# A change to a kernel

A Trainium2 kernel in raw Bass. Each change is traced through the code before it is run; then its result is given, and at the end why.

## The inputs

From the reference program:

~~~python
D_MODEL = 1024
BATCH = 1
SEQ = 256
DEPTH = 2
ROPE_THETA = 10000.0
EPS = 1e-6
LN_EPS = 1e-5
MLA_H = 8
MLA_NOPE = 64
MLA_ROPE = 32
MLA_V = 64
Q_LORA = 256
KV_LORA = 128
ATTN_BLOCK = 128
GDN_H = 4
GDN_DK = 128
GDN_DV = 128
CONV_W = 4
GDN_CHUNK = 64
ML_H = 4
ML_DK = 64
ML_DV = 128
ML_CHUNK = 64
SWA_H = 8
SWA_KV = 2
SWA_D = 64
WINDOW = 128
N_EXPERTS = 64
N_GROUPS = 8
TOPK_GROUPS = 4
TOP_K = 8
D_EXPERT = 256
D_SHARED = 256
ROUTED_SCALE = 2.5
DISPATCH_BLOCK = 128
DN_ALPHA = (2 * DEPTH) ** 0.25
DN_BETA = (8 * DEPTH) ** -0.25
EV_SIZES = (Q_LORA, KV_LORA + MLA_ROPE, GDN_H * GDN_DK, GDN_H * GDN_DK, GDN_H * GDN_DV, GDN_H, GDN_H, GDN_H * GDN_DV)
OD_SIZES = (ML_H * ML_DK, ML_H * ML_DK, ML_H * ML_DV, ML_H, ML_H, ML_H * ML_DV, SWA_H * SWA_D, SWA_KV * SWA_D, SWA_KV * SWA_D)
EV_IN = sum(EV_SIZES)
OD_IN = sum(OD_SIZES)
EV_MIX = MLA_H * MLA_V + GDN_H * GDN_DV
OD_MIX = ML_H * ML_DV + SWA_H * SWA_D
kernel_name = "hybrid_mla_gdn_mlstm_swa_moe_deepnorm"
~~~

The reference program's inputs, by name, type and shape:

~~~text
x: float32 [1, 256, 1024]
positions: int32 [1, 256]
ev_w_in: float32 [1, 1024, 2472]
mla_q_norm: float32 [1, 256]
mla_w_qb: float32 [1, 256, 768]
mla_kv_norm: float32 [1, 128]
mla_w_kvb: float32 [1, 128, 1024]
gdn_conv: float32 [1, 4, 1536]
gdn_a_log: float32 [1, 4]
gdn_dt_bias: float32 [1, 4]
gdn_norm: float32 [1, 128]
ev_w_out: float32 [1, 1024, 1024]
od_w_in: float32 [1, 1024, 2312]
mlstm_b_i: float32 [1, 4]
mlstm_b_f: float32 [1, 4]
mlstm_norm: float32 [1, 512]
swa_sinks: float32 [1, 8]
od_w_out: float32 [1, 1024, 1024]
ln1_g: float32 [2, 1024]
ln1_b: float32 [2, 1024]
router_w: float32 [2, 1024, 64]
router_b: float32 [2, 64]
moe_w_gate: float32 [2, 64, 1024, 256]
moe_w_up: float32 [2, 64, 1024, 256]
moe_w_down: float32 [2, 64, 256, 1024]
shared_w_gate: float32 [2, 1024, 256]
shared_w_up: float32 [2, 1024, 256]
shared_w_down: float32 [2, 256, 1024]
ln2_g: float32 [2, 1024]
ln2_b: float32 [2, 1024]
~~~

## The kernel

This version passes the check below. Parts that the changes do not touch are left out, as marked.

~~~python
from contextlib import ExitStack
import numpy as np
import concourse.bass as bass
from concourse import mybir
F32 = mybir.dt.float32
BF16 = mybir.dt.bfloat16
F32R = mybir.dt.float32r
I32 = mybir.dt.int32
ALU = mybir.AluOpType
ACT = mybir.ActivationFunctionType
AX = mybir.AxisListType
P = 128
D = 1024
S = 256
NT = S // P
KD = D // P
HALF = KD // 2
BANK = 512
# ... lines 19 to 23 left out
FE = 256
KF = FE // P
CAPACITY = 32
SLOTS = NT * CAPACITY
# ... lines 28 to 30 left out
SHARED_OFFSET = 204736
# ... lines 32 to 37 left out
ALPHA = float(4 ** 0.25)
# ... lines 39 to 44 left out
MLA_H, MLA_N, MLA_R, MLA_V = 8, 64, 32, 64
MLA_QK = MLA_N + MLA_R
Q_LORA, KV_LORA = 256, 128
GH, GD = 4, 128
HALF_T = P // 2
CONV_W = 4
LH, LK, LV = 4, 64, 128
WH, WKV, WD = 8, 2, 64
# ... lines 53 to 70 left out
def zeroed(nc, made):
    numbers = sorted(sem.num for sem in made.values())
    first = numbers[0]
    for i, n in enumerate(numbers):
        if i + 1 == len(numbers) or numbers[i + 1] != n + 1:
            nc.gpsimd.sem_clear(range(first, n + 1))
            first = numbers[i + 1] if i + 1 < len(numbers) else 0
# ... lines 78 to 89 left out
def persistent(ctx, nc):
# ... lines 91 to 101 left out
    k.cos = sb("rope_cos", [P, NT, MLA_R // 2 + WD // 2])
    k.sin = sb("rope_sin", [P, NT, MLA_R // 2 + WD // 2])
# ... lines 104 to 111 left out
    k.gate_bias = sb("mlstm_gate_bias", [LH, 2])
    k.ident = sb("identity", [P, P])
# ... lines 114 to 119 left out
    k.psum = ctx.enter_context(nc.psum_tensor("psum", [P, 8, BANK], F32))
# ... lines 121 to 123 left out
def constants_vector(nc, k, s):
    nc.vector.memset(k.ident[:], 0.0)
# ... lines 126 to 132 left out
    nc.vector.memset(k.eps[:, 1:2], float(np.pi / 2)).then_inc(s.zeros, 1)
def constants_gpsimd(nc, k, s, pool):
    step = Chain(pool, s.constants)
# ... lines 136 to 139 left out
    pool.wait_ge(s.zeros, 1)
    step(nc.gpsimd.affine_select(out=k.ident[:], in_=k.ident[:], pattern=[[-1, P]],
                                 compare_op=ALU.not_equal, fill=1.0, base=0, channel_multiplier=1))
    step(nc.gpsimd.tensor_copy(k.ident_bf[:], k.ident[:]))
    step(nc.gpsimd.affine_select(out=k.before_bf[:], in_=k.ones_bf[:], pattern=[[1, P]],
                                 compare_op=ALU.is_gt, fill=0.0, base=0, channel_multiplier=-1))
    step(nc.gpsimd.affine_select(out=k.upto[:], in_=k.ones[:], pattern=[[1, P]],
                                 compare_op=ALU.is_ge, fill=0.0, base=0, channel_multiplier=-1))
    step(nc.gpsimd.affine_select(out=k.no_later[:, P:2 * P], in_=k.no_later[:, P:2 * P], pattern=[[-1, P]],
                                 compare_op=ALU.is_ge, fill=NEG, base=0, channel_multiplier=1))
    step(nc.gpsimd.affine_select(out=k.no_later_T[:], in_=k.no_later_T[:], pattern=[[1, P]],
                                 compare_op=ALU.is_ge, fill=NEG, base=0, channel_multiplier=-1))
    step(nc.gpsimd.affine_select(out=k.off_strict[:], in_=k.off_strict[:], pattern=[[-1, P]],
                                 compare_op=ALU.is_gt, fill=-NEG, base=0, channel_multiplier=1))
    step(nc.gpsimd.affine_select(out=k.block8[:], in_=k.block8[:], pattern=[[-8, P // 8], [0, 8]],
                                 compare_op=ALU.is_ge, fill=0.0, base=0, channel_multiplier=1))
    step(nc.gpsimd.affine_select(out=k.block8[:], in_=k.block8[:], pattern=[[8, P // 8], [0, 8]],
                                 compare_op=ALU.is_ge, fill=0.0, base=7, channel_multiplier=-1))
def residual(nc, k, w, t, half):
    cols = slice(half * BANK, (half + 1) * BANK)
# ... lines 160 to 171 left out
EXPERT_SEMAPHORES = dict(
    experts="router gu0a gu0b gu1a gu1b dn0 dn1 dn_first dn_norm dn_tokens",
    moe="mixed variance1 root1 normed1 tables shared_w shared_wd xT_psum xT dve x_high parts logits scores selected places "
# ... lines 175 to 183 left out
def load_up_single(sp, k, d, layer, place, pair, which, half, sem):
    own = slice(place * KD * FE, (place + 1) * KD * FE)
    sp.dma_start(k.w_up[2 + half][:].rearrange("p a k f -> p (a k f)")[:, own].unsqueeze(1).unsqueeze(1),
# ... lines 187 to 200 left out
def output_and_experts(nc, k, d, layer, x, s, border, chunks, mixer, out=None, fetch_next=None):
# ... lines 202 to 272 left out
        half = k.w_up[2 * par + kk // HALF][:].rearrange("p a k f -> p (a k f)")
        return half.rearrange("p (e a k f) -> p e a k f", e=2, a=2, k=HALF)[:, e, :, kk % HALF, :]
    def pe_up(par, i, landed, taken=None, by_tiles=False):
        for kk in range(KD):
# ... lines 277 to 284 left out
            for e in range(2):
                own = (2 * i + e) * SLOTS
                last = nc.tensor.matmul(k.psum[e * SLOTS:(e + 1) * SLOTS, 6, :], xsel[:, kk, own:own + SLOTS],
# ... lines 288 to 291 left out
    def pe_gather(taken, matched, chunks):
        pe_wait = nc.tensor.wait_ge
        pe_wait(s.match, matched)
        for kk in chunks:
            if kk >= 3:
                pe_wait((s.xsel_a, s.xsel_b)[(kk - 3) % 2], taken + (kk - 3) // 2 + 1)
            for t in range(NT):
                cols = slice(t * 8 * CAPACITY, (t + 1) * 8 * CAPACITY)
                for part in (x_high, x_low):
                    last = nc.tensor.matmul(k.psum[:, gather_bank[kk], cols], part[:, t, kk, :],
                                            match[:, t].rearrange("p e s -> p (e s)"), start=part is x_high, stop=part is x_low)
# ... lines 303 to 307 left out
    def pe_first_gather(t, j):
        for c in range(2):
            cols = slice(c * 8 * CAPACITY, (c + 1) * 8 * CAPACITY)
            for part in (x_high, x_low):
                last = nc.tensor.matmul(k.psum[:, first_bank[j], cols], part[:, t, 2 * j + c, :],
                                        match[:, t].rearrange("p e s -> p (e s)"), start=part is x_high, stop=part is x_low)
        return last
    def pe_gather_two(bank):
        for c in range(4):
            for t in range(NT):
                cols = slice(c * P + t * 2 * CAPACITY, c * P + (t + 1) * 2 * CAPACITY)
                for part in (x_high, x_low):
                    last = nc.tensor.matmul(k.psum[:, bank, cols], part[:, t, 4 * (bank - 4) + c, :],
                                            match[:, t, 0:2, :].rearrange("p e s -> p (e s)"), start=part is x_high,
                                            stop=part is x_low)
        return last
    def two_filled(first):
        return [xsel[:, first:first + 4, 0:P].rearrange("p c (e t s) -> p c t e s", e=2, t=NT)[:, :, t] for t in range(NT)]
    def two_gathered(bank):
        return [k.psum[:, bank, :].rearrange("p (c t e s) -> p c t e s", c=4, t=NT, e=2)[:, :, t] for t in range(NT)]
    def pe_slot_gates(pairs=4):
        for j in range(pairs):
            for e in range(2):
                for t in range(NT):
                    own = (e * NT + t) * CAPACITY
                    last = nc.tensor.matmul(k.psum[own:own + CAPACITY, 7, 3 * j:3 * j + 3], match_bf[:, 2 * j + e, t, :],
                                            quad_gates[:, t, 2 * j + e, :], start=True, stop=True)
        return last
    def pe_turn(early=False):
        for j in range(KF):
            last = nc.tensor.transpose(k.psum[:, turn_bank(early), j * P:(j + 1) * P], h[:, j * P:(j + 1) * P], k.ident[:])
# ... lines 339 to 344 left out
    def pe_combine(i, step, begin=False, done=None):
        for o in (high, low):
            for t in range(NT):
                for half in range(2):
                    e = half if step == 0 else 1 - half
                    rows = slice((e * NT + t) * CAPACITY, (e * NT + t + 1) * CAPACITY)
# ... lines 351 to 355 left out
    def pe_last_combine(half, step):
        for o in (high, low):
            for t in range(NT):
                e = t if step == 0 else 1 - t
                rows = slice((e * NT + t) * CAPACITY, (e * NT + t + 1) * CAPACITY)
# ... lines 361 to 370 left out
    def flat(ap):
        return ap.rearrange("p a b -> p (a b)")
# ... lines 373 to 428 left out
    def tensor(pe):
# ... lines 430 to 436 left out
        def turn_x(t):
            pe.wait_ge(s.normed1, t + 1)
            for b in range(2):
                for c in range(4):
                    last = nc.tensor.transpose(k.psum[:, 4 + b, c * P:(c + 1) * P], k.x[:, t, (4 * b + c) * P:(4 * b + c + 1) * P],
                                               k.ident[:])
# ... lines 443 to 512 left out
        def shared_turn():
            pe.wait_ge(s.shared_h, NT)
            for t in range(NT):
                for j in range(KF):
                    last = nc.tensor.transpose(k.psum[:, 5, (t * KF + j) * P:(t * KF + j + 1) * P], sh[:, t, j * P:(j + 1) * P],
                                               k.ident[:])
            last.then_inc(s.shared_hT_psum, 1)
        def pair(q, i, first=False, final=False):
# ... lines 521 to 557 left out
            if first and i == 3:
# ... lines 559 to 570 left out
        for i in range(2, 4):
            pair(0, i, first=True)
# ... lines 573 to 594 left out
        with pe.If(n_over > 0):
# ... lines 596 to 599 left out
            nc.tensor.transpose(k.psum[:, 6, 0:P], k.ident[:], k.ident[:]).then_inc(s.combined, 1)
# ... lines 601 to 619 left out
            nc.tensor.transpose(k.psum[:, 6, 0:P], k.ident[:], k.ident[:]).then_inc(s.y_ready, 2 * NT)
    def scalar(act):
# ... lines 622 to 636 left out
        def scores(t):
            act.wait_ge(s.logits, t + 1)
            nc.scalar.activation(score[:, t, :], k.psum[:, 3 * t, 0:N_EXP], ACT.Sigmoid).then_inc(s.scores, 1)
# ... lines 640 to 644 left out
        scores(0)
        take_xT(1)
        high_part(1)
        scores(1)
# ... lines 649 to 763 left out
    def vector(dve):
# ... lines 765 to 767 left out
        step = Chain(dve, s.dve)
# ... lines 769 to 788 left out
        def group_heads(t):
            dve.wait_ge(s.scores, t + 1)
# ... lines 791 to 858 left out
        def overflow_table():
            dve.wait_ge(s.places, NT + 1)
            step(nc.vector.tensor_copy(flat(count[:]), k.psum[0:MAX_OVER, 0, 2 * N_EXP:(2 + NT) * N_EXP]))
# ... lines 862 to 874 left out
            step(nc.vector.tensor_scalar(table[:, 1:2], table[:, 1:2], 1.0, float(CAPACITY), ALU.add, ALU.mult))
# ... lines 876 to 968 left out
        for half in range(2):
# ... lines 970 to 999 left out
        else:
            for half in range(2):
                part = slice(half * BANK, (half + 1) * BANK)
                nc.vector.scalar_tensor_tensor(k.x[:, 1, part], w.resid[:, 1, part], w.rstd[:, 1:2], k.ln[:, 1, part], ALU.mult,
                                               ALU.add).then_inc(s.normed, 1)
    return named(sync=sync, tensor=tensor, scalar=scalar, gpsimd=gpsimd, vector=vector, last_root=last_root)
def flat(ap):
    return ap.rearrange("p a b -> p (a b)")
EVEN_SEMAPHORES = dict(
    evp="small w1 w2 vec lat_psum lat g_psum tap conv g freq angle sines",
    mla="root normed latT_psum latT q_psum kv_psum q_sb kv_sb q_ready k_ready "
        "qkT_psum qT kT scores masked max probs scaled turned pT mixed done act_ssq",
# ... lines 1012 to 1024 left out
TWO_PI_LOW = float(2 * np.pi - TWO_PI_HIGH - TWO_PI_MID)
# ... lines 1026 to 1031 left out
        last = nc.tensor.matmul(place, w[:, kk, (c % GH) * P:(c % GH + 1) * P], k.xT[:, kk, :],
                                start=kk == 0, stop=kk == KD - 1)
# ... lines 1034 to 1037 left out
        last = nc.vector.scalar_tensor_tensor(y, raw[:, i:i + S], e.cols[:, i * G_CHUNKS + c:i * G_CHUNKS + c + 1],
                                              y, ALU.mult, ALU.add)
        if i < CONV_W - 1:
            step(last)
    return last
def latent_columns(k):
    return k.w_up[0][:].rearrange("p a k f -> p (a k f)")[:, 0:KD * (EV_LAT + 2 * GH)]
def even_first_loads(sp, k, d, first):
    xT, w0 = k.xT[:].rearrange("p k t -> p (k t)"), latent_columns(k)
    for quarter, here in enumerate((first.in_0, first.in_1, first.in_2, first.in_3)):
        of = lambda n: slice(quarter * n // 4, (quarter + 1) * n // 4)
        sp.dma_start(xT[:, of(KD * S)], d.xT[:, of(KD * S)]).then_inc(here, 16)
        n = KD * (EV_LAT + 2 * GH)
        sp.dma_start(w0[:, of(n)], d.ev_lat[:, of(n)]).then_inc(here, 16)
HEADS, HV = 8, 64
def attention_tensor(nc, pe, s, k, a, meanwhile=None):
    for t in range(NT):
        keys = (t + 1) * P
        for b in range(4):
            pe.wait_ge(s.qT, b + 1)
            pe.wait_ge(s.kT, b + 1)
            if t:
                pe.wait_ge(s.masked, b + 1)
            for i in range(2):
                last = nc.tensor.matmul(k.psum[:, 4 + b, i * S:i * S + keys], a.qT(2 * b + i, t),
                                        a.kT(2 * b + i, keys), start=True, stop=True)
            last.then_inc(s.scores, 1)
        if meanwhile is not None:
            meanwhile(t)
        for half in range(2):
            pe.wait_ge(s.scaled, 8 * t + 4 * half + 4)
            if t:
                pe.wait_ge(s.mixed, half + 1)
            for kt in range(t + 1):
                for i in range(4):
                    last = nc.tensor.transpose(k.psum[:, 2 * half + kt, i * P:(i + 1) * P],
                                               a.pr[:, 4 * half + i, kt * P:(kt + 1) * P], k.ident[:])
            last.then_inc(s.turned, 1)
        for half in range(2):
            pe.wait_ge(s.pT, half + 1 if t == 0 else 4 + 2 * half)
            for b in range(2):
                for i in range(2):
                    for kt in range(t + 1):
                        last = nc.tensor.matmul(k.psum[i * HV:(i + 1) * HV, 2 * half, b * P:(b + 1) * P],
# ... lines 1082 to 1085 left out
def attention_scalar(nc, act, s, k, a, meanwhile=None):
    for t in range(NT):
        keys = (t + 1) * P
        act.wait_ge(s.max, t + 1)
        for h in range(HEADS):
            nc.scalar.activation(a.pr[:, h, 0:keys], a.pr[:, h, 0:keys], ACT.Exp, bias=a.nb[:, h:h + 1], scale=a.scale,
                                 accum_out=a.den[:, h:h + 1]).then_inc(s.probs, 1)
        if a.sinks is not None:
            act.wait_ge(s.sunk, t + 1)
            nc.scalar.activation(a.sunk[:], a.sunk[:], ACT.Exp).then_inc(s.sink_exp, 1)
        if meanwhile is not None:
            meanwhile(t)
        for half in range(2):
            act.wait_ge(s.turned, 2 * t + half + 1)
            if t:
                act.wait_ge(s.done, half + 1)
            for kt in range(t + 1):
                nc.scalar.copy(a.pT[:, half, kt, :], k.psum[:, 2 * half + kt, :]).then_inc(s.pT, 1)
def attention_vector(nc, dve, step, s, k, a, meanwhile=None):
    for t in range(NT):
        keys = (t + 1) * P
        for b in range(4):
            dve.wait_ge(s.scores, 4 * t + b + 1)
            if t:
                dve.wait_ge(s.turned, 2)
            nc.vector.tensor_tensor(a.pr[:, 2 * b:2 * b + 2, 0:keys],
                                    k.psum[:, 4 + b, :].rearrange("p (h c) -> p h c", h=2)[:, :, 0:keys],
                                    over(a.mask[:, 2 * P - keys:], 1, 2), ALU.add).then_inc(s.masked, 1)
        dve.wait_ge(s.masked, 4 * t + 4)
        step(nc.vector.tensor_reduce(a.mx[:], a.pr[:, :, 0:keys], AX.X, ALU.max))
        if a.sinks is None:
            nc.vector.tensor_scalar(a.nb[:], a.mx[:], -a.scale, None, ALU.mult).then_inc(s.max, 1)
        else:
            step(nc.vector.scalar_tensor_tensor(a.mx[:], a.mx[:], a.scale, a.sinks[:], ALU.mult, ALU.max))
            nc.vector.tensor_scalar(a.nb[:], a.mx[:], -1.0, None, ALU.mult).then_inc(s.max, 1)
            nc.vector.tensor_tensor(a.sunk[:], a.sinks[:], a.mx[:], ALU.subtract).then_inc(s.sunk, 1)
        for half in range(2):
            hs = slice(4 * half, 4 * half + 4)
            dve.wait_ge(s.probs, 8 * t + 4 * half + 4)
            if a.sinks is not None:
                dve.wait_ge(s.sink_exp, t + 1)
                step(nc.vector.tensor_tensor(a.den[:, hs], a.den[:, hs], a.sunk[:, hs], ALU.add))
            step(nc.vector.reciprocal(a.dinv[:, hs], a.den[:, hs]))
            for h in range(4 * half, 4 * half + 4):
                nc.vector.tensor_scalar(a.pr[:, h, 0:keys], a.pr[:, h, 0:keys], a.dinv[:, h:h + 1], None,
# ... lines 1131 to 1133 left out
        for half in range(2):
# ... lines 1135 to 1137 left out
def rope(nc, step, tmp, first, second, out1, out2, c, sn):
    n = first.shape[1]
    t1, t2, t3, t4 = (x[:, 0:n, :] for x in tmp)
    cc, ss = over(c, 1, n), over(sn, 1, n)
    step(nc.vector.tensor_tensor(t1, first, cc, ALU.mult))
    step(nc.vector.tensor_tensor(t2, second, ss, ALU.mult))
    step(nc.vector.tensor_tensor(t3, second, cc, ALU.mult))
    step(nc.vector.tensor_tensor(t4, first, ss, ALU.mult))
    step(nc.vector.tensor_tensor(out1, t1, t2, ALU.subtract))
    step(nc.vector.tensor_tensor(out2, t3, t4, ALU.add))
# ... lines 1148 to 1167 left out
def even_mixer(nc, k, d, e, first, x, border, s, m, g):
    end = EVEN_OFFSET
    def take(name, shape, dt=F32):
        nonlocal end
        tile, end = nc.alloc_sbuf_tensor_at(f"even_{name}", shape, dt, offset=end), end + -(-int(np.prod(shape[1:])) * 4 // 32) * 32
        return tile
    def again(name, shape, offset):
        return nc.alloc_sbuf_tensor_at(f"even_{name}", shape, F32, offset=offset)
    H, C = GH, GH * GD
# ... lines 1177 to 1182 left out
    D_t = take("decay_t", [P, NT, C])
    Dn = take("decay_n", [P, NT, C])
# ... lines 1185 to 1188 left out
    freq = take("freq", [P, (MLA_R + WD) // 2])
    ang = take("ang", [P, NT, (MLA_R + WD) // 2])
    turns = take("turns", [P, NT, (MLA_R + WD) // 2])
# ... lines 1192 to 1201 left out
    at_qk = end
# ... lines 1203 to 1206 left out
    tmp = [take(f"tmp{i}", [P, MLA_H, MLA_R // 2]) for i in range(4)]
    krot = take("krot", [P, NT, MLA_R])
    at_kT = end
    mkT = take("kT", [MLA_QK, MLA_H, S])
# ... lines 1211 to 1213 left out
    mqT = again("qT", [MLA_QK, MLA_H, S], at_raw)
    wide = again("wide", [P, NT, C], at_pT)
    q, kk_ = again("q", [P, NT, C], at_raw), again("k", [P, NT, C], at_raw + 4 * NT * C)
    v, kb = again("gv", [P, NT, C], at_kT), again("kb", [P, NT, C], at_kT + 4 * NT * C)
    HC, HALF_C = GH * HALF_T, 4 * NT * GH * HALF_T
    squares, inverse = again("squares", [P, NT, C], at_qk), again("inverse", [P, NT, C], at_qk + 4 * NT * C)
    A0, B0 = (again(n, [P, NT, HC], at_qk + HALF_C * i) for i, n in enumerate(("ma", "mb")))
    Z0, Lo = (again(n, [P, NT, HC], at_qk + 8 * NT * C + HALF_C * i) for i, n in enumerate(("mz", "off_block")))
    Cm, QW = (again(n, [P, NT, HC], at_v + HALF_C * i) for i, n in enumerate(("mc", "cross")))
    A1, B1 = (again(n, [P, NT, HC], at_raw + HALF_C * i) for i, n in enumerate(("ma_next", "mb_next")))
    o_squares = again("o_squares", [P, NT, C], at_v)
    D_tb, Dn_b, Dn_o = (again(n, [P, NT, HC], at_pT + HALF_C * i)
                        for i, n in enumerate(("decay_t_block", "decay_n_block", "decay_n_rest")))
    eye = again("eye", [P, HALF_T], at_pT + 3 * HALF_C)
    qg1, kg0 = again("qg1", [P, C], at_latT), again("kg0", [P, C], at_acc)
    kbg1, qgT1 = again("kbg1", [P, C], at_v_raw), again("qgT1", [P, H, GD], at_v_raw + 4 * C)
    st = again("state", [P, C], at_tmp)
    LT, Z4 = (k.xT[:, 2 * i:2 * i + 2, :].rearrange("p c t -> p (c t)").rearrange("p (t c) -> p t c", t=NT)
              for i in range(2))
    AT = k.xT[:, 4:8, :].rearrange("p c t -> p (c t)").rearrange("p (t c) -> p t c", t=NT)
    vn, o, nw1 = D_t, Dn, qg1
    n_conv = CONV_W * G_CHUNKS
    slot = lambda i: k.w_up[i][:].rearrange("p a k f -> p (a k f)")
    MH, QK, HR = MLA_H, MLA_QK, MLA_R // 2
    mq = qk[:, 0:NT * MH * QK].rearrange("p (t h c) -> p t h c", t=NT, h=MH)
    kc = qk[:, NT * MH * QK:].rearrange("p (t h c) -> p t h c", t=NT, h=MH)
    v_acc = k.mixT[:, 4:8, :]
    a = named(pr=qk[:, 0:MH * S].rearrange("p (h c) -> p h c", h=MH), pT=pT, mx=mx, nb=nb, den=den, dinv=dinv,
              scale=float(QK ** -0.5), mask=k.no_later, sinks=None, chunk=0,
              qT=lambda h, t: mqT[:, h, t * P:(t + 1) * P], kT=lambda h, keys: mkT[:, h, 0:keys],
              v=lambda h, kt: mv[:, kt, h, :])
    wq = k.w_down[2].rearrange("p j n -> p (j n)")[:, 0:2 * MH * QK].rearrange("p (c n) -> p c n", c=2)
    wkv = k.w_down[3][:, 0, :]
    beta, decay = e.lat[:, :, EV_LAT:EV_LAT + H], e.lat[:, :, EV_LAT + H:EV_LAT + 2 * H]
    qT, kT, kbT = e.gT[:, 0:H, :], e.gT[:, H:2 * H, :], e.gT[:, 2 * H:3 * H, :]
    heads = lambda ap: ap.rearrange("p (h c) -> p h c", h=H)
    bank = lambda b: k.psum[:, b, :]
    per_head = lambda ap: over(ap, 2, GD)
    PRODUCTS = {1: 2, 2: 2, 3: 1, 4: 4, 5: 2, 6: 2, 7: 1, 8: 3, 9: 1}
    V_TAKEN = {1: 1, 2: 1, 3: 1, 4: 2, 5: 1, 6: 1, 7: 1, 8: 2, 9: 0}
    A_TAKEN = {1: 1, 2: 1, 3: 0, 4: 3, 5: 1, 6: 1, 7: 0, 8: 2, 9: 1}
    rows = [slice(c * HALF_T, (c + 1) * HALF_T) for c in range(2)]
    def reached(counts, n, t, upto=None):
        return NT * sum(counts[y] for y in range(1, n)) + t * counts[n] + (counts[n] if upto is None else upto)
    def block(ap, row, col):
# ... lines 1259 to 1261 left out
    def sync(sp):
        even_first_loads(sp, k, d, first)
# ... lines 1264 to 1273 left out
        sp.dma_start(k.x[:], d.x.rearrange("b (t p) n -> p (b t) n", p=P)).then_inc(first.x, 16)
# ... lines 1275 to 1277 left out
        for half, (used, n) in enumerate(((s.g_psum, QK_CHUNKS), (s.g_psum, G_CHUNKS))):
# ... lines 1279 to 1283 left out
    def tensor(pe):
# ... lines 1285 to 1290 left out
        for quarter, here in enumerate((first.in_0, first.in_1, first.in_2)):
# ... lines 1292 to 1294 left out
        pe.wait_ge(first.in_3, 32)
# ... lines 1296 to 1313 left out
        def turned_latents():
            pe.wait_ge(m.normed, 1)
            pe.wait_ge(g.cum, 1)
            for c in range(3):
                for t in range(NT):
                    last = nc.tensor.transpose(k.psum[:, (7, 7, 4)[c], (c % 2) * S + t * P:(c % 2) * S + (t + 1) * P],
                                               e.lat[:, t, c * P:(c + 1) * P], k.ident[:])
# ... lines 1321 to 1353 left out
        for b in range(4):
            for i in range(2):
                for t in range(NT):
                    last = nc.tensor.transpose(k.psum[0:QK, b, i * S + t * P:i * S + (t + 1) * P], mq[:, t, 2 * b + i, :], k.ident[:])
# ... lines 1358 to 1360 left out
        for b in range(4):
            for i in range(2):
                for t in range(NT):
                    last = nc.tensor.transpose(k.psum[0:QK, 4 + b, i * S + t * P:i * S + (t + 1) * P], kc[:, t, 2 * b + i, :], k.ident[:])
            last.then_inc(m.qkT_psum, 1)
        def meanwhile(t):
# ... lines 1367 to 1372 left out
            else:
                pe.wait_ge(m.masked, 8)
# ... lines 1375 to 1378 left out
        def naturals(i, banks):
            for t in range(NT):
                for h in range(H):
                    last = nc.tensor.transpose(k.psum[:, banks[t], h * P:(h + 1) * P],
                                               e.gT[:, i * H + h, t * P:(t + 1) * P], k.ident[:])
                last.then_inc(g.nat_psum, 1)
        def turned_rows(i, t):
            pe.wait_ge(g.scaled, 3 * t + i + 1)
            for h in range(H):
                last = nc.tensor.transpose(k.psum[:, (6, 4, 2)[i] + t, h * P:(h + 1) * P],
                                           (q, kk_, kb)[i][:, t, h * P:(h + 1) * P], k.ident[:])
            last.then_inc(g.T_psum, 1)
        def pair(t, i):
            tok = slice(t * P, (t + 1) * P)
            half = [slice(t * P + c * HALF_T, t * P + (c + 1) * HALF_T) for c in range(2)]
            lhs, rhs = ((kT, kbT), (kbT, kT), (kT, qT))[i]
# ... lines 1395 to 1436 left out
        for h in range(H):
            last = nc.tensor.transpose(k.psum[:, 1, h * P:(h + 1) * P], qg1[:, h * P:(h + 1) * P], k.ident[:])
        last.then_inc(g.T_psum, 1)
        def mm(t, b, left_t, right, halves=((0, 0), (1, 1))):
            for h in range(H):
                cols = slice(h * HALF_T, (h + 1) * HALF_T)
# ... lines 1443 to 1446 left out
        def turn(t, b, src):
            for h in range(H):
                cols = slice(h * HALF_T, (h + 1) * HALF_T)
                for c in range(2):
                    last = nc.tensor.matmul(k.psum[rows[c], 4 * t + b, cols], src[rows[c], t, cols], k.ident[rows[c], rows[c]],
                                            start=True, stop=True)
            last.then_inc(g.prod, 1)
        def across(t, b, left_t, right):
            for h in range(H):
                cols = slice(h * HALF_T, (h + 1) * HALF_T)
# ... lines 1457 to 1505 left out
        for h in range(H):
            cols = slice(h * P, (h + 1) * P)
# ... lines 1508 to 1510 left out
        for h in range(H):
            cols = slice(h * P, (h + 1) * P)
# ... lines 1513 to 1517 left out
        for h in range(H):
            cols = slice(h * P, (h + 1) * P)
            last = nc.tensor.matmul(k.psum[:, 2, cols], kg0[:, cols], vn[:, 0, cols], start=True, stop=True)
        last.then_inc(g.step_psum, 1)
        for h in range(H):
            cols = slice(h * P, (h + 1) * P)
# ... lines 1524 to 1527 left out
        for h in range(H):
            cols = slice(h * P, (h + 1) * P)
# ... lines 1530 to 1534 left out
        for h in range(H):
            cols = slice(h * P, (h + 1) * P)
# ... lines 1537 to 1539 left out
    def mixed_tile(pe, t):
        pe.wait_ge(g.on, t + 1)
        for h in range(H):
            last = nc.tensor.transpose(k.psum[:, 4 + t, h * P:(h + 1) * P], o[:, t, h * P:(h + 1) * P], k.ident[:])
# ... lines 1544 to 1548 left out
    def scalar(act):
# ... lines 1550 to 1563 left out
        act.wait_ge(border.zeros, 1)
# ... lines 1565 to 1587 left out
        nc.scalar.activation(flat(k.sin[:]), flat(ang[:]), ACT.Sin).then_inc(s.sines, 1)
        nc.scalar.activation(flat(k.cos[:]), flat(turns[:]), ACT.Sin, bias=k.eps[:, 1:2], scale=-1.0).then_inc(s.sines, 1)
# ... lines 1590 to 1605 left out
        for b in range(4):
            act.wait_ge(m.qkT_psum, b + 1)
            nc.scalar.copy(mqT[:, 2 * b:2 * b + 2, :].rearrange("p h c -> p (h c)"), k.psum[0:QK, b, :]).then_inc(m.qT, 1)
# ... lines 1609 to 1627 left out
        for t in range(NT):
            for h in range(H):
                cols = slice(h * P, (h + 1) * P)
# ... lines 1631 to 1638 left out
        def take_turned(i, t):
            act.wait_ge(g.T_psum, 3 * t + i + 1)
            nc.scalar.copy((qT, kT, kbT)[i][:, :, t * P:(t + 1) * P], heads(bank((6, 4, 2)[i] + t))).then_inc(g.T_a, 1)
# ... lines 1642 to 1652 left out
        def evict(n, t):
# ... lines 1654 to 1670 left out
            if n == 9:
                made(1)
                nc.scalar.mul(block(inverse[:, t, :], 0, 1), narrow(bank(4 * t + 1)[:, 0:HC])[rows[0]], -1.0).then_inc(g.sub_a, 1)
# ... lines 1674 to 1679 left out
        nc.scalar.mul(nw1[:], bank(5), -1.0).then_inc(g.st, 1)
# ... lines 1681 to 1690 left out
    def gpsimd(pool):
        half_m, half_s = MLA_R // 2, WD // 2
        for i in range(half_m):
            nc.gpsimd.memset(freq[:, i:i + 1], float(np.float32(ROPE_THETA) ** -np.float32(2 * i / MLA_R)))
        for i in range(half_s):
            last = nc.gpsimd.memset(freq[:, half_m + i:half_m + i + 1],
                                    float(np.float32(ROPE_THETA) ** -np.float32(2 * i / WD)))
# ... lines 1698 to 1703 left out
        step = Chain(pool, g.masks)
        step(nc.gpsimd.tensor_tensor(eye[:], k.ident[:, rows[0]], k.ident[:, rows[1]], ALU.add))
# ... lines 1706 to 1723 left out
    def vector(dve, step):
# ... lines 1725 to 1728 left out
        step(nc.vector.tensor_tensor(blk[:], blk[:], k.ident[:], ALU.subtract))
# ... lines 1730 to 1734 left out
        an, n = flat(ang[:]), flat(turns[:])
        step(nc.vector.tensor_scalar(n, an, float(1 / (2 * np.pi)), None, ALU.mult))
        step(nc.vector.tensor_scalar(n, n, ROUND, None, ALU.add))
        step(nc.vector.tensor_scalar(n, n, ROUND, None, ALU.subtract))
        for part in (TWO_PI_HIGH, TWO_PI_MID, TWO_PI_LOW):
            step(nc.vector.scalar_tensor_tensor(an, n, -part, an, ALU.mult, ALU.add))
# ... lines 1741 to 1759 left out
        def decays(t):
            dve.wait_ge(g.cum_psum, 1 + t + 1)
            for h in range(H):
                cols = slice(h * P, (h + 1) * P)
# ... lines 1764 to 1770 left out
        step(nc.vector.reciprocal(flat(rinv[:]), flat(root[:])))
# ... lines 1772 to 1785 left out
        for t in range(NT):
            rope(nc, step, tmp, e.lat[:, t:t + 1, k0:k0 + HR], e.lat[:, t:t + 1, k0 + HR:k0 + MLA_R],
                 krot[:, t:t + 1, 0:HR], krot[:, t:t + 1, HR:], k.cos[:, t, 0:HR], k.sin[:, t, 0:HR])
# ... lines 1789 to 1797 left out
        for t in range(NT):
            dve.wait_ge(m.q_sb, 2 * t + 2)
            r1, r2 = mq[:, t, :, MLA_N:MLA_N + HR], mq[:, t, :, MLA_N + HR:]
            rope(nc, step, tmp, r1, r2, r1, r2, k.cos[:, t, 0:HR], k.sin[:, t, 0:HR])
        nc.vector.engine_nop().then_inc(m.q_ready, 1)
        for b in range(4):
            dve.wait_ge(m.qkT_psum, 4 + b + 1)
            nc.vector.tensor_copy(mkT[:, 2 * b:2 * b + 2, :].rearrange("p h c -> p (h c)"), k.psum[0:QK, 4 + b, :]).then_inc(m.kT, 1)
# ... lines 1806 to 1820 left out
        for t in range(NT):
            nc.vector.scalar_tensor_tensor(heads(q[:, t, :]), heads(q[:, t, :]), float(GD ** -0.5),
# ... lines 1823 to 1827 left out
            nc.vector.tensor_copy(kT[:, :, t * P:(t + 1) * P], heads(bank(4 + t))).then_inc(g.T_v, 1)
        one = over(eye[:], 1, H)
# ... lines 1830 to 1887 left out
        dve.wait_ge(first.x, 16)
# ... lines 1889 to 1892 left out
        last = nc.tensor.matmul(k.psum[:, 2 * t + half, :], k.mixT[:, c, t * P:(t + 1) * P], columns_of(k, 2 + half)[:, c, :],
                                start=begin and c == chunks[0], stop=True, skip_group_check=True)
# ... lines 1895 to 1909 left out
OD_K = LH * LK
OD_V = 2 * OD_K
OD_GATES = OD_V + LH * LV
OD_O = OD_GATES + 2 * LH
OD_SQ = OD_O + LH * LV
OD_SK = OD_SQ + WH * WD
OD_END = OD_SK + 2 * WKV * WD
MEMORY, WINDOWED = range(0, 4), range(4, 8)
ODD_SEMAPHORES = dict(
    odp="bias sq_w qk_w kv_w v_w o_w out_w small zeros mask xT_psum xT skv_psum skv sq_psum sq roped mq_psum mk_psum mqT mkT "
        "gates_psum gates_read vec vec_gates act_gates",
    win="v_psum v o_psum o qT_psum kT_psum qT kT scores masked max sunk sink_exp probs scaled turned pT mixed done",
    mem="rows wide_psum cols_psum cols floor qk_psum exps_in exps pairs out_psum num ssq root normed turned mixed")
def odd_mixer(nc, k, d, x, moe, border, p, w, m):
    end = ODD_OFFSET
    def take(name, shape, dt=F32):
        nonlocal end
        tile, end = nc.alloc_sbuf_tensor_at(f"odd_{name}", shape, dt, offset=end), end + -(-int(np.prod(shape[1:])) * 4 // 32) * 32
        return tile
# ... lines 1929 to 1938 stand in the diff
    rows = {n: take(n, [LH, S]) for n in ("decay", "rest", "stab")}
    sq = take("sq", [P, NT, WH, WD])
    sv = take("sv", [P, NT, WKV, WD])
    sinks = take("sinks", [P, WH])
    nat_gates = take("gates", [P, NT, 2 * LH])
    mx, nb, den, dinv, sunk = (take(n, [P, WH]) for n in ("max", "negmax", "den", "dinv", "sunk"))
    cols = take("cols", [P, 2 * NT, H])
    floor, m_den, m_rden, ssq, root = (take(n, [P, NT, H]) for n in ("floor", "m_den", "m_rden", "ssq", "root"))
    at_gates = end
    raw_i, raw_f, lp, run, off = (take(n, [LH, S]) for n in ("raw_i", "raw_f", "lp", "run", "none"))
    g = named(**{n: take(n, [LH, S])[:] for n in ("mag", "t", "u", "d", "tiny", "log")})
    assert end <= SHARED_OFFSET - 8 * KF * D
    sel = again("head_rows", [H, H, P], at_gates)
    ex = again("exps", [P, H, S + P], at_gates + 4 * C)
    pT = again("pT", [P, 2, 2, WH // 2 * P], SHARED_OFFSET)
    tmp = [again(f"tmp{i}", [P, WH, WD // 2], SHARED_OFFSET + 4 * WH * WD // 2 * i) for i in range(4)]
    sk_raw = again("sk_raw", [P, NT, WKV, WD], SHARED_OFFSET + 8 * WH * WD)
# ... lines 1956 to 1968 stand in the diff
    KV, KVG = 2 * WKV * WD, 2 * WKV * WD + 2 * LH
    heads = lambda ap: ap.rearrange("p (h c) -> p h c", h=H)
    bank = lambda b: k.psum[:, b, :]
    wide = lambda h: k.psum[:, 4 + h // 2, (h % 2) * S:(h % 2 + 1) * S]
    pair_bank = (7, 6, 1, 3)
    kv_bank, sq_bank = (6, 0), (7, 1)
    def first_loads(sp):
        sp.wait_ge(border.cleared, 1)
        for i, src in enumerate((d.mlstm_b_i, d.mlstm_b_f)):
            sp.dma_start(k.gate_bias[:, i:i + 1], src.rearrange("o h -> h o")).then_inc(p.bias, 16)
        sp.wait_ge(moe.up, PAIRS - 1)
        sp.dma_start(columns_of(k, 1), win[:, :, OD_SQ:OD_SK]).then_inc(p.sq_w, 16)
        sp.dma_start(columns_of(k, 0), win[:, :, 0:OD_V]).then_inc(p.qk_w, 16)
        sp.wait_ge(moe.down_b, PAIRS - 1)
        sp.dma_start(kv_w[:, :, 0:KV], win[:, :, OD_SK:OD_END]).then_inc(p.kv_w, 16)
        sp.dma_start(kv_w[:, :, KV:KVG], win[:, :, OD_GATES:OD_O]).then_inc(p.kv_w, 16)
    def sync(sp):
# ... lines 1986 to 1989 left out
        sp.dma_start(m_gain[:], d.mlstm_norm.to_broadcast([P, C])).then_inc(p.small, 16)
        sp.dma_start(sinks[:], d.swa_sinks.to_broadcast([P, WH])).then_inc(p.small, 16)
# ... lines 1992 to 1996 left out
        for half, used in enumerate((w.v_psum, w.o_psum)):
# ... lines 1998 to 2002 left out
    def tensor(pe):
        pe.wait_ge(border.cleared, 1)
        def turn_x(t):
            pe.wait_ge(moe.normed, t + 1)
            for b in range(2):
                for c in range(4):
                    last = nc.tensor.transpose(k.psum[:, 4 + b, c * P:(c + 1) * P], k.x[:, t, 4 * b + c:D:KD], k.ident[:])
# ... lines 2010 to 2029 left out
        pe.wait_ge(p.qk_w, 16)
        channels(0, 2).then_inc(p.mq_psum, 1)
        pe.wait_ge(p.skv, 3 * NT)
        for i in range(2):
            for t in range(NT):
                last = nc.tensor.transpose(k.psum[0:LH, 4 + i, t * P:(t + 1) * P], nat_gates[:, t, i * LH:(i + 1) * LH], k.ident[:])
        last.then_inc(p.gates_psum, 1)
        channels(1, 3).then_inc(p.mk_psum, 1)
        pe.wait_ge(p.roped, NT)
        for b in range(2):
            for i in range(2):
                for t in range(NT):
                    last = nc.tensor.transpose(k.psum[:, 6 + b, i * S + t * P:i * S + (t + 1) * P],
# ... lines 2043 to 2059 stand in the diff
                pe.wait_ge(p.o_w, 16)
                for u in range(NT):
                    pe.wait_ge(w.v, u + 1)
                    tokens(u, columns_of(k, 3), bank(1 + 2 * u)).then_inc(w.o_psum, 1)
                pe.wait_ge(m.rows, 1)
                pe.wait_ge(w.masked, 8)
                for i, r in enumerate(("rest", "stab")):
                    for u in range(NT):
                        last = nc.tensor.transpose(k.psum[:, 6, (NT * i + u) * H:(NT * i + u + 1) * H],
                                                   rows[r][:, u * P:(u + 1) * P], k.ident[0:H, 0:H])
                last.then_inc(m.cols_psum, 1)
                for h in range(H):
                    last = nc.tensor.matmul(wide(h), sel[:, h, :], rows["decay"][:], start=True, stop=True)
                last.then_inc(m.wide_psum, 1)
# ... lines 2074 to 2083 stand in the diff
        pe.wait_ge(m.pairs, H)
        for t in range(NT):
            for h in range(H):
                place = k.psum[:, 4 + 2 * t + h // 2, (h % 2) * (LV + 1):(h % 2 + 1) * (LV + 1)]
                for kt in range(t + 1):
                    first = S if kt else t * P
                    last = nc.tensor.matmul(place, weights[:, h, first:first + P], v1[:, kt, h, :], start=kt == 0, stop=kt == t)
            last.then_inc(m.out_psum, 1)
        output_product(nc, k, 0, 1, WINDOWED, begin=True)
        output_product(nc, k, 1, 0, WINDOWED, begin=True)
    def mixed_tile(pe, t):
        def turned(u):
            pe.wait_ge(m.num, 4)
            pe.wait_ge(m.normed, u + 1)
            for h in range(H):
                last = nc.tensor.transpose(k.psum[:, 4 + u, h * P:(h + 1) * P], o[:, u, h * P:(h + 1) * P], k.ident[:])
# ... lines 2100 to 2105 left out
    def scalar(act):
# ... lines 2107 to 2110 left out
        def take_kv(t):
            act.wait_ge(p.skv_psum, t + 1)
            kv = k.psum[:, kv_bank[t], 0:KVG]
            nc.scalar.copy(sk_raw[:, t].rearrange("p g c -> p (g c)"), kv[:, 0:KV // 2]).then_inc(p.skv, 1)
            nc.scalar.copy(sv[:, t].rearrange("p g c -> p (g c)"), kv[:, KV // 2:KV]).then_inc(p.skv, 1)
            nc.scalar.copy(nat_gates[:, t, :], kv[:, KV:KVG]).then_inc(p.skv, 1)
        def take_sq(t):
            act.wait_ge(p.sq_psum, t + 1)
            nc.scalar.copy(sq[:, t].rearrange("p h c -> p (h c)"), bank(sq_bank[t])).then_inc(p.sq, 1)
        take_xT(0)
        border.last_root(act)
        take_kv(0)
        take_xT(1)
        take_sq(0)
        take_kv(1)
        take_sq(1)
# ... lines 2127 to 2137 stand in the diff
        def meanwhile(t):
            for u in range(NT):
                if t == 0:
                    act.wait_ge(w.v_psum, u + 1)
                    nc.scalar.copy(v1[:, u, :, 0:LV], heads(bank(1 + 2 * u))).then_inc(w.v, 1)
                else:
                    act.wait_ge(w.o_psum, u + 1)
                    nc.scalar.activation(gate_o[:, u, :], bank(1 + 2 * u), ACT.Sigmoid).then_inc(w.o, 1)
        attention_scalar(nc, act, w, k, a, meanwhile)
        act.wait_ge(border.cleared, 2)
        act.wait_ge(m.cols, 1)
        nc.scalar.activation(flat(floor[:]), flat(cols[:, NT:, :]), ACT.Exp, scale=-1.0).then_inc(m.floor, 1)
        act.wait_ge(m.exps_in, 1)
        for h in range(H):
            nc.scalar.activation(ex[:, h, P:S], wide(h)[:, P:], ACT.Exp, bias=cols[:, 0, h:h + 1]).then_inc(m.exps, 1)
            nc.scalar.activation(ex[:, h, 0:P], ex[:, h, 0:P], ACT.Exp).then_inc(m.exps, 1)
            nc.scalar.activation(ex[:, h, S:], ex[:, h, S:], ACT.Exp).then_inc(m.exps, 1)
        for t in range(NT):
            act.wait_ge(m.out_psum, t + 1)
            for half in range(2):
                nc.scalar.copy(num[:, t, 2 * half:2 * half + 2, :].rearrange("p h c -> p (h c)"),
                               k.psum[:, 4 + 2 * t + half, 0:2 * (LV + 1)]).then_inc(m.num, 1)
        for t in range(NT):
            act.wait_ge(m.ssq, t + 1)
            nc.scalar.activation(root[:, t, :], ssq[:, t, :], ACT.Sqrt, bias=k.eps[:, 0:1], scale=1.0 / LV).then_inc(m.root, 1)
        for t in range(NT):
            act.wait_ge(m.turned, t + 1)
# ... lines 2165 to 2175 stand in the diff
                                compare_op=ALU.is_ge, fill=NEG, base=0, channel_multiplier=1).then_inc(p.mask, 1)
        pool.wait_ge(p.skv_psum, NT)
        pool.wait_ge(p.xT, 2 * NT)
        pool.wait_ge(p.out_w, 32)
        border.clear_experts()
        pool.engine_nop().then_inc(border.cleared, 1)
    def vector(dve, step):
# ... lines 2183 to 2194 stand in the diff
            nc.vector.engine_nop().then_inc(p.roped, 1)
        dve.wait_ge(p.gates_psum, 1)
        dve.wait_ge(p.bias, 32)
        step(nc.vector.tensor_scalar(raw_i[:], k.psum[0:LH, 4, 0:S], k.gate_bias[:, 0:1], None, ALU.add))
        step(nc.vector.tensor_scalar(raw_f[:], k.psum[0:LH, 5, 0:S], k.gate_bias[:, 1:2], None, ALU.add))
        nc.vector.engine_nop().then_inc(p.gates_read, 1)
# ... lines 2201 to 2207 stand in the diff
            if t == 0:
                step(nc.vector.scalar_tensor_tensor(raw_f[:], raw_f[:], 0.0, lp[:], ALU.min, ALU.subtract))
                step(nc.vector.tensor_tensor_scan(run[:], raw_f[:], off[:], 0.0, ALU.add, ALU.add))
                step(nc.vector.tensor_tensor_scan(rows["stab"][:], raw_f[:], raw_i[:], 0.0, ALU.add, ALU.max))
                step(nc.vector.tensor_tensor(rows["decay"][:], run[:], rows["stab"][:], ALU.subtract))
                step(nc.vector.tensor_tensor(rows["rest"][:], raw_i[:], run[:], ALU.subtract))
                step(nc.vector.tensor_copy(sel[:], over(k.ident[0:H, 0:H], 2, P)))
                nc.vector.engine_nop().then_inc(m.rows, 1)
            else:
                dve.wait_ge(m.cols_psum, 1)
                nc.vector.tensor_copy(cols[:].rearrange("p i h -> p (i h)"), k.psum[:, 6, 0:2 * NT * H]).then_inc(m.cols, 1)
                dve.wait_ge(m.cols, 1)
                dve.wait_ge(m.wide_psum, 1)
                for h in range(H):
                    for u in range(NT):
                        place = slice(S, S + P) if u else slice(0, P)
# ... lines 2224 to 2230 left out
        for h in range(H):
            dve.wait_ge(m.exps, 3 * h + 3)
            dve.wait_ge(m.qk_psum, h + 1)
            nc.vector.tensor_tensor(weights[:, h, :], ex[:, h, :], k.psum[:, pair_bank[h], 0:S + P], ALU.mult).then_inc(m.pairs, 1)
# ... lines 2235 to 2254 left out
def decoder_trunk(nc, d):
    with ExitStack() as ctx:
        k = persistent(ctx, nc)
        border = semaphores(ctx, nc, "border", "cleared zeros constants")
# ... lines 2259 to 2261 left out
        *even, first = semaphore_groups(made_mixer, EVEN_SEMAPHORES)
        odd = semaphore_groups(renamed(made_mixer, ODD_SEMAPHORES), ODD_SEMAPHORES)
        e = even_shared(ctx, nc, k, first)
        even_part = even_mixer(nc, k, d, e, first, x, border, *even)
# ... lines 2266 to 2338 left out
~~~

## The check

Each version is built for the chip and then run in the instruction-level simulator with its race detector on. The run must end, and the outputs must be finite and agree with the reference within bounds. A version can fail by a data race, a semaphore race, a deadlock, NaN or inf, wrong values, a read of memory that it has not written, or a refusal by the build. The simulator fills memory that was never written with NaN and refuses most reads of bytes that still belong to an earlier tile.

## Change 1, to the kernel above

~~~diff
--- before.py
+++ after.py
@@ -1929,10 +1929,10 @@
     def again(name, shape, offset):
         return nc.alloc_sbuf_tensor_at(f"odd_{name}", shape, F32, offset=offset)
     H, C = LH, LH * LV
-    mkT = take("mkT", [P, LH, S])
+    mkT = take("mkT", [P, 2, S])
     v1 = take("v1", [P, NT, LH, LV + 1])
     window = take("window", [P, 2 * P])
-    sk = take("sk", [P, NT, WKV, 2, 2, WD])
+    sk = take("sk", [P, NT, WKV, 2, WD])
     mqT = take("mqT", [P, 2, S])
     gate_o = take("gate_o", [P, NT, C])
     m_gain = take("m_gain", [P, C])
@@ -1956,13 +1956,15 @@
     num = again("num", [P, NT, H, LV + 1], SHARED_OFFSET)
     at_qk = SHARED_OFFSET + 16 * C
     shared_w = again("shared_weights", [P, 2, KD, FE], SHARED_OFFSET - 8 * KF * D)
-    qT, kT = again("qT", [P, WH // 2, S], at_qk), again("kT", [P, WKV, 2, S], at_qk + 8 * C)
+    qT, kT = again("qT", [P, WH // 2, S], at_qk), again("kT", [P, WKV, S], at_qk + 8 * C)
     o, squares = again("out", [P, NT, C], at_qk), again("squares", [P, NT, C], at_qk + 8 * C)
     pr, weights = again("pr", [P, WH, S], RESID_OFFSET), again("weights", [P, H, S + P], RESID_OFFSET)
     group = WH // WKV
+    def own_rows(h):
+        return slice(h % 2 * WD, (h % 2 + 1) * WD)
     a = named(pr=pr, pT=pT, mx=mx, nb=nb, den=den, dinv=dinv, sunk=sunk, scale=float(WD ** -0.5), mask=window, sinks=sinks, chunk=4,
-              qT=lambda h, t: qT[:, h // 2, t * P:(t + 1) * P],
-              kT=lambda h, keys: kT[:, h // group, h % 2, 0:keys],
+              qT=lambda h, t: qT[own_rows(h), h // 2, t * P:(t + 1) * P],
+              kT=lambda h, keys: kT[own_rows(h), h // group, 0:keys],
               v=lambda h, kt: sv[:, kt, h // group, :])
     win = d.od_w_in[0].rearrange("(p k) n -> p k n", k=KD)
     kv_w = k.w_down_both[:, 0:2].rearrange("p e j n -> p (e j n)").rearrange("p (k n) -> p k n", k=KD)
@@ -2043,17 +2045,16 @@
                                                sq[:, t, 4 * b + 2 * i:4 * b + 2 * i + 2, :].rearrange("p h c -> p (h c)"), k.ident[:])
             last.then_inc(w.qT_psum, 1)
         for u in range(WKV):
-            for i in range(2):
-                for t in range(NT):
-                    last = nc.tensor.transpose(k.psum[:, u, i * S + t * P:i * S + (t + 1) * P],
-                                               sk[:, t, u, i, :, :].rearrange("p u c -> p (u c)"), k.ident[:])
+            for t in range(NT):
+                last = nc.tensor.transpose(k.psum[:, u, t * P:(t + 1) * P],
+                                           sk[:, t, u, :, :].rearrange("p u c -> p (u c)"), k.ident[:])
             last.then_inc(w.kT_psum, 1)
         pe.wait_ge(p.gates_read, 1)
         def meanwhile(t):
             if t == 0:
                 pe.wait_ge(p.v_w, 16)
                 pe.wait_ge(p.mqT, 1)
-                pe.wait_ge(p.mkT, H)
+                pe.wait_ge(p.mkT, 1)
                 for u in range(NT):
                     tokens(u, columns_of(k, 2), bank(1 + 2 * u)).then_inc(w.v_psum, 1)
             else:
@@ -2074,10 +2075,12 @@
                 pe.wait_ge(w.o, NT)
         attention_tensor(nc, pe, w, k, a, meanwhile)
         pe.wait_ge(m.cols, 1)
-        for h in range(H):
-            nc.tensor.matmul(k.psum[:, pair_bank[h], 0:S], mkT[:, h, 0:P], mqT[:, h // 2, :], start=True, stop=True)
-            nc.tensor.matmul(k.psum[:, pair_bank[h], S:S + P], mkT[:, h, P:], mqT[:, h // 2, P:], start=True,
-                             stop=True).then_inc(m.qk_psum, 1)
+        for b in range(2):
+            for h in (2 * b, 2 * b + 1):
+                nc.tensor.matmul(k.psum[:, pair_bank[h], 0:S], mkT[own_rows(h), b, 0:P], mqT[own_rows(h), b, :], start=True, stop=True)
+            for h in (2 * b, 2 * b + 1):
+                nc.tensor.matmul(k.psum[:, pair_bank[h], S:S + P], mkT[own_rows(h), b, P:], mqT[own_rows(h), b, P:], start=True,
+                                 stop=True).then_inc(m.qk_psum, 1)
         pe.wait_ge(p.out_w, 64)
         pe.wait_ge(w.mixed, 4)
         output_product(nc, k, 0, 0, WINDOWED, begin=True)
@@ -2127,11 +2130,8 @@
         act.wait_ge(p.mq_psum, 1)
         nc.scalar.copy(flat(mqT[:]), bank(2)).then_inc(p.mqT, 1)
         log1p_exp_scalar(nc, act, p.vec_gates, p.act_gates, 0, g)
-        act.wait_ge(p.zeros, 4)
         act.wait_ge(p.mk_psum, 1)
-        for h in range(H):
-            part = slice((h % 2) * LK, (h % 2 + 1) * LK)
-            nc.scalar.mul(mkT[part, h, :], k.psum[part, 3, (h // 2) * S:(h // 2 + 1) * S], float(LK ** -0.5)).then_inc(p.mkT, 1)
+        nc.scalar.mul(flat(mkT[:]), bank(3), float(LK ** -0.5)).then_inc(p.mkT, 1)
         for b in range(2):
             act.wait_ge(w.qT_psum, b + 1)
             nc.scalar.copy(flat(qT[:, 2 * b:2 * b + 2, :]), bank(6 + b)).then_inc(w.qT, 2)
@@ -2165,11 +2165,9 @@
             nc.scalar.copy(k.mixT[:, 0:H, t * P:(t + 1) * P], heads(bank(4 + t))).then_inc(m.mixed, 1)
     def gpsimd(pool):
         pool.wait_ge(moe.y_ready, 2 * NT)
-        nc.gpsimd.memset(sk[:], 0.0).then_inc(p.zeros, 1)
-        nc.gpsimd.memset(mkT[:], 0.0).then_inc(p.zeros, 1)
         nc.gpsimd.memset(window[:], 0.0).then_inc(p.zeros, 1)
         nc.gpsimd.memset(v1[:, :, :, LV:], 1.0).then_inc(p.zeros, 1)
-        pool.wait_ge(p.zeros, 4)
+        pool.wait_ge(p.zeros, 2)
         nc.gpsimd.affine_select(out=window[:, 0:P], in_=window[:, 0:P], pattern=[[1, P]],
                                 compare_op=ALU.is_gt, fill=NEG, base=0, channel_multiplier=-1).then_inc(p.mask, 1)
         nc.gpsimd.affine_select(out=window[:, P:], in_=window[:, P:], pattern=[[-1, P]],
@@ -2183,12 +2181,12 @@
         dve.wait_ge(border.cleared, 1)
         step(nc.vector.memset(off[:], 0.0))
         half, own = WD // 2, slice(MLA_R // 2, None)
-        dve.wait_ge(p.zeros, 4)
+        dve.wait_ge(p.zeros, 2)
         for t in range(NT):
             dve.wait_ge(p.skv, 3 * t + 1)
-            rope(nc, step, tmp, sk_raw[:, t, :, 0:half], sk_raw[:, t, :, half:], sk[:, t, :, 0, 0, 0:half],
-                 sk[:, t, :, 0, 0, half:], k.cos[:, t, own], k.sin[:, t, own])
-            step(nc.vector.tensor_copy(sk[:, t, :, 1, 1, :], sk[:, t, :, 0, 0, :]))
+            rope(nc, step, tmp, sk_raw[:, t, :, 0:half], sk_raw[:, t, :, half:], sk[:, t, :, 0, 0:half],
+                 sk[:, t, :, 0, half:], k.cos[:, t, own], k.sin[:, t, own])
+            step(nc.vector.tensor_copy(sk[:, t, :, 1, :], sk[:, t, :, 0, :]))
             dve.wait_ge(p.sq, t + 1)
             q1, q2 = sq[:, t, :, 0:half], sq[:, t, :, half:]
             rope(nc, step, tmp, q1, q2, q1, q2, k.cos[:, t, own], k.sin[:, t, own])
@@ -2201,7 +2199,7 @@
         log1p_exp_vector(nc, dve, step, p.vec_gates, p.act_gates, 0, raw_f[:], lp[:], g)
         for u in range(WKV):
             dve.wait_ge(w.kT_psum, u + 1)
-            nc.vector.tensor_copy(flat(kT[:, u, :, :]), bank(u)).then_inc(w.kT, 2)
+            nc.vector.tensor_copy(kT[:, u, :], bank(u)[:, 0:S]).then_inc(w.kT, 2)
         dve.wait_ge(p.small, 32)
         dve.wait_ge(p.mask, 2)
         def meanwhile(t):
~~~

### Trace

1. The diff in order, without judgement.
- `mkT` goes from [P, 4, 256] (4096 B per partition) to [P, 2, 256] (2048 B). `sk` goes from [P, 2, 2, 2, 2, 64] (4096 B) to [P, 2, 2, 2, 64] (2048 B). Later `take` tiles move down by 2048 B, then by 4096 B.
- `kT` becomes [P, WKV, S]. `own_rows(h)` is 0:64 for even h and 64:128 for odd h. The `a.qT` and `a.kT` lambdas now take those 64 partitions.
- PE: the `sk` transposes fill only columns 0:256 of banks 0 and 1. The wait on `p.mkT` drops from 4 to 1.
- PE: the mLSTM products use K=64 operands into `pair_bank` 7, 6, 1, 3, in a new order.
- ACT: the wait on `p.zeros` is gone. One multiply fills `mkT`.
- Pool: two memsets are gone, so `p.zeros` ends at 2.
- DVE: the wait becomes 2, `rope` writes the 5-D `sk`, and the `kT` copy reads half a bank.

2. Semaphore counts. `p.zeros` gets one increment from the `window` memset and one from the `v1` memset, total 2. Pool and DVE both wait for 2. The ACT wait for 4 is removed, so no printed wait asks for 4. `p.mkT` gets one increment and PE waits for 1. `w.kT` still rises by 2 per u, to 4, and `pe.wait_ge(s.kT, b + 1)` needs 1 to 4: b=0,1 need u=0 and b=2,3 need u=1. That matches head group h//4, since heads 0..3 use u=0. `m.qk_psum` is incremented by the second matmul of each head in head order 0, 1, 2, 3, and DVE waits `h + 1`. Matmuls complete in program order, so head h's first half is done as well. The counts leave no deadlock.

3. Layout of `sk` and `kT`. `rope` gets `first` as [P, 2, 32] and writes `sk[:, t, :, 0, 0:half]`, also [P, 2, 32]. The `step` copy fills `sk[:, t, :, 1, :]` from index 0, so both 64-element copies are written for both u, and no zero fill is needed. The transpose input `sk[:, t, u, :, :]` flattens to 128 columns, so PSUM rows 0:64 hold copy 0 and rows 64:128 hold copy 1. Columns t*128 for t=0,1 fill 0:256, and the copy reads exactly `bank(u)[:, 0:S]`. Nothing unwritten is read here.

4. Layout of `qT` and `mkT`. The `sq` transpose takes heads 4b+2i and 4b+2i+1, and the copy lands in `qT[:, 2b+i]`. Head h is thus in pair h//2 at rows `own_rows(h)`. For h=5 that is pair 2, rows 64:128, against `kT[64:128, 1]`, the second copy of the key for group 1. Old `mkT[part, h, :]` read bank 3 columns (h//2)*256, and the new flat multiply puts those in `mkT[:, h//2, :]` on the same partitions. Dropping the zero half from the contraction leaves the sum unchanged. Values agree.

5. Does ACT now write `mkT` too early? `p.mk_psum` comes from `channels(1, 3)`, issued after `pe.wait_ge(p.skv, 3 * NT)`, while `turn_x` waits on `moe.normed`. The new x tokens are therefore normalised before this weight product. `sk` is still written only after `p.zeros` reaches 2, which follows `moe.y_ready`.

6. Moved tiles. `m_gain` and `sinks` are loaded by DMA 4096 B lower. The waits in front of them at 1986 to 1989 are left out, and so is the earlier map of those bytes. This cannot be decided from the printed lines. The total shrinks, so the assert on `end` is safer than before.

7. The K=64 matmuls of the mLSTM part. The order is bank 7 from rows 0:64, bank 6 from rows 64:128, bank 7 from rows 0:64, bank 6 from rows 64:128. For b=1 it is banks 1, 3, 1, 3. Each bank only ever gets one row tile, so neighbours that overlap in the array write different banks. That place is closed.

8. The same question for the unchanged score loop: do both heads of a pair share a bank? With `for i in range(2)`, the output is `k.psum[:, 4 + b, i * S:i * S + keys]`. At t=0, b=0:
- i=0 is head 0: `qT[0:64, 0, 0:128]`, `kT[0:64, 0, 0:128]`, into bank 4 columns 0:128, all 128 partitions.
- i=1 is head 1: `qT[64:128, 0, 0:128]`, `kT[64:128, 0, 0:128]`, into bank 4 columns 256:384, all 128 partitions.
Operands starting at partitions 0 and 64 with K=64 sit in different row groups. Before the change both had K=128 and filled every row, so they could not run side by side.

9. Does anything keep them apart? The waits on `s.qT`, `s.kT` and `s.masked` stand before the i loop, and there is no wait between the two matmuls. Per the Trainium skill on the tensor engine, tiles with distinct row groups run concurrently, starting about 4 ns apart. In-order completion does not remove the overlap. Per the Trainium skill on PSUM, two TensorE writes from different row tiles of one tiling mode into one bank × quadrant raise PSUM_COLLISION, measured at 4 or more fp32 columns, and software must synchronise them. Disjoint columns do not help, because the bank is a single RAM. Here 128 columns are written at t=0 and 256 at t=1, in all four quadrants.

10. How often? b=1 repeats it in bank 5 (heads 2 and 3), up to b=3 in bank 7. At t=1 all four banks repeat. The even mixer's calls use 96 rows (`MLA_QK`) starting at partition 0 for every head, so they do not alternate row tiles. Only the odd layer is hit.

11. Other passing places with split rows: `turn` uses `rows[c]` on both input and output, so its two row tiles land in different quadrants of a bank. That is the allowed form, unlike step 8.

12. Operand legality. Starts at partitions 0 and 64 with 64 rows are valid tile positions. Outputs stay within one 2 KiB bank: the mLSTM output ends at column 384 and scores end at 512. Both sides of each matmul start at the same partition. The build has no visible ground for refusal.

13. Weighing. Counts, shapes, values and initialisation hold. The fault is the unordered pair of row tiles writing one bank in `attention_tensor`, met at the first score pair of the odd layer. The likely result is a data race reported as a PSUM bank conflict. The remaining doubt is whether the simulator's detector models row-tile concurrency; if it treats the PE queue as ordered, the version should pass. The unseen DMA waits of step 6 would also give a race.

Verdict before the run: it fails with a data race (chance of passing: 27 in 100).

### Result

The version failed with a data race.

~~~text
PsumBankConflict: PSUM bank conflict (core 0): PE WRITE(psum) and the earlier PE WRITE(psum) both use PSUM bank 4, partitions 0-31, and nothing orders them: the earlier instruction is PE instruction #2602 and engine PE is only synchronized with PE instructions through #2599. PSUM collision: two Tensor Engine matmuls from different row tiles (stationary operands at SBUF partitions 0 and 64, tiling mode 64x128) write the same PSUM bank quadrant (partitions 0-127 and 0-127) without ordering. The PE array runs different row tiles of one tiling mode concurrently; on trn2 this is NRT error 1004 (PSUM_COLLISION) at 4 or more fp32 columns per matmul and silently wrong sums at 1-2 columns.
Prior Instruction I-3694 :  PE Matmult wait:S[mla_mixed]>=1 out=[dt.float32@psum_set+2048:[[4096, 128], [1, 128]]] in=[dt.float32@odd_kT_169_set:[[512, 64], [1, 128]], dt.float32@odd_qT_168_set:[[1024, 64], [1, 128]]] start_tensor_calc=True stop_tensor_calc=True tile_size=(64, 128) tile_position=(0, 0) 
Current Instruction I-3695 :  PE Matmult out=[dt.float32@psum_set+2304:[[4096, 128], [1, 128]]] in=[dt.float32@odd_kT_169_set+32768:[[512, 64], [1, 128]], dt.float32@odd_qT_168_set+65536:[[1024, 64], [1, 128]]] start_tensor_calc=True stop_tensor_calc=True tile_size=(64, 128) tile_position=(64, 0)  update:S[mla_done]++1
~~~

## Trying a fix

Steps 8 and 9 found this fault. PE instruction #2602 is the first score matmul, `odd_kT` rows 0 to 63 into bank 4 at byte 2048. The current one reads rows 64 to 127 and writes byte 2304. Giving each bank heads of one parity makes its row tile unique.

~~~diff
--- before.py
+++ after.py
@@ -1055,11 +1055,12 @@
         keys = (t + 1) * P
         for b in range(4):
-            pe.wait_ge(s.qT, b + 1)
-            pe.wait_ge(s.kT, b + 1)
+            pe.wait_ge(s.qT, 2 * (b // 2) + 2)
+            pe.wait_ge(s.kT, 2 * (b // 2) + 2)
             if t:
                 pe.wait_ge(s.masked, b + 1)
             for i in range(2):
-                last = nc.tensor.matmul(k.psum[:, 4 + b, i * S:i * S + keys], a.qT(2 * b + i, t),
-                                        a.kT(2 * b + i, keys), start=True, stop=True)
+                h = 4 * (b // 2) + b % 2 + 2 * i
+                last = nc.tensor.matmul(k.psum[:, 4 + b, i * S:i * S + keys], a.qT(h, t),
+                                        a.kT(h, keys), start=True, stop=True)
             last.then_inc(s.scores, 1)
         if meanwhile is not None:
@@ -1109,5 +1110,6 @@
             if t:
                 dve.wait_ge(s.turned, 2)
-            nc.vector.tensor_tensor(a.pr[:, 2 * b:2 * b + 2, 0:keys],
+            quad = slice(4 * (b // 2), 4 * (b // 2) + 4)
+            nc.vector.tensor_tensor(a.pr[:, quad, 0:keys].rearrange("p (i r) c -> p r i c", r=2)[:, b % 2],
                                     k.psum[:, 4 + b, :].rearrange("p (h c) -> p h c", h=2)[:, :, 0:keys],
                                     over(a.mask[:, 2 * P - keys:], 1, 2), ALU.add).then_inc(s.masked, 1)
~~~

Banks 4 to 7 now hold heads 0 and 2, 1 and 3, 4 and 6, 5 and 7, so neighbouring row tiles write different banks. The DVE copy returns each score to its own head of `pr`. The even mixer shares this code; its `qT` and `kT` counts reach 4, so waits of 2 and 4 are met. The `masked` count still frees each bank. The main doubts are the left-out DMA waits before `m_gain` and any fault hidden behind the first. Chance of passing: 82 in 100.

The patched version passed the check.

The run confirms that heads of one parity per bank remove the conflict and that `pr` still receives the right heads; the patched version was not run on a chip. One correction: the cause calls 2048 and 2304 bytes, but `psum_set+2048` counts fp32 elements, and bank 4 starts at byte 8192. The patch cures the fault. In the odd mixer both heads of one bank now share a row tile, and the even mixer's first scores wait for two `qT` and `kT` copies.

## Why change 1 failed

The deciding rule is in the message and in the Trainium skill on PSUM: two row tiles of one tiling mode may not write one bank and quadrant unordered, and disjoint columns do not help. The old zero-padded `kT` protected these lines, since K=128 occupied every row. A chip would be harmed: the skill page reports error 1004 at 4 or more fp32 columns. This kernel on a chip: not run.

The trace in hindsight. The forecast was right. Steps 8 and 9 decided it. The result settles step 13's doubt, since the checker does model row-tile concurrency. Step 6 rested on left-out lines about the DMA waits; the patched version leaves those lines alone and passes in the simulator. It also keeps the mLSTM order of step 7 and the `turn` form of step 11.

To carry over. When matmul operands shrink from K=128 to part of the partitions, as when zero padding is removed, so that they lie in different row tiles, check every pair of matmuls from different row tiles that nothing but the tensor queue orders for outputs in the same PSUM bank and quadrant, whatever their columns.
